# A change to a kernel

A Trainium2 kernel in Tile. Each change is traced through the code before it is run; then its result is given, and at the end why.

## The reference

~~~python
import math
import jax, jax.numpy as jnp
from jax import lax
import numpy as np
D_MODEL = 1024
BATCH = 1
SEQ = 1024
DEPTH = 1
HEAD_DIM = 64
POOL_WIDTH = D_MODEL // 4
POOL_WINDOWS = (2, 4, 8, 16)
POOL_GROUPS = len(POOL_WINDOWS)
POOL_GROUP_DIM = POOL_WIDTH // POOL_GROUPS
ATTN_WIDTH = D_MODEL - POOL_WIDTH
ATTN_HEADS = ATTN_WIDTH // HEAD_DIM
DILATION_CFG = ((128, 1), (512, 4), (2048, 16))
N_DIL = len(DILATION_CFG)
HEADS_PER_DIL = ATTN_HEADS // N_DIL
ATTN_OUT_WIDTH = HEADS_PER_DIL * HEAD_DIM
IN_PROJ_WIDTH = POOL_WIDTH + 3 * ATTN_WIDTH
OUT_PROJ_WIDTH = POOL_WIDTH + ATTN_OUT_WIDTH
ROT_DIM = HEAD_DIM // 4
ROPE_THETA = 500000.0
D_FF = 11 * D_MODEL // 4
CONV_WIDTH = 3
BLOCK = 128
NORM_EPS = 1e-6
N_MOD = 6
kernel_name = "hybrid_pool_dilated_attn_convffn_block"
def rms_norm(x, g):
    x32 = x.astype(jnp.float32)
    y = x32 * lax.rsqrt(jnp.mean(x32 * x32, axis=-1, keepdims=True) + NORM_EPS)
    return (y * g.astype(jnp.float32)).astype(x.dtype)
def partial_rope(t, cos, sin):
    half = ROT_DIM // 2
    t1 = t[..., :half]
    t2 = t[..., half:ROT_DIM]
    return jnp.concatenate(
        [t1 * cos - t2 * sin, t2 * cos + t1 * sin, t[..., ROT_DIM:]], axis=-1)
def causal_multiscale_pool(u, w_pool, b_pool, pool_scale):
    B, S, _ = u.shape
    u32 = u.astype(jnp.float32).reshape(B, S, POOL_GROUPS, POOL_GROUP_DIM)
    cs = jnp.cumsum(u32, axis=1)
    t = jnp.arange(S, dtype=jnp.float32)
    means = []
    for gi, w in enumerate(POOL_WINDOWS):
        csg = cs[:, :, gi]
        lagged = jnp.pad(csg[:, :S - w], ((0, 0), (w, 0), (0, 0)))
        count = jnp.minimum(t + 1.0, float(w))
        means.append((csg - lagged) / count[None, :, None])
    mixed = jnp.stack(means, axis=2) - u32
    y = jnp.einsum('bsgc,gcd->bsgd', mixed, w_pool.astype(jnp.float32)) + b_pool.astype(jnp.float32)
    return (y.reshape(B, S, POOL_WIDTH) * pool_scale.astype(jnp.float32)).astype(u.dtype)
def dilated_window_attention(q, k, v, window, dilation):
    B, S, H, hd = q.shape
    span = window // dilation
    assert span <= BLOCK
    chunk = dilation * BLOCK
    s_pad = -(-S // chunk) * chunk
    padw = ((0, 0), (0, s_pad - S), (0, 0), (0, 0))
    q, k, v = (jnp.pad(a.astype(jnp.float32), padw) for a in (q, k, v))
    nb = s_pad // chunk
    qb, kb, vb = (a.reshape(B, nb, BLOCK, dilation, H, hd) for a in (q, k, v))
    def with_prev(a):
        prev = jnp.pad(a[:, :-1], ((0, 0), (1, 0), (0, 0), (0, 0), (0, 0), (0, 0)))
        return jnp.concatenate([prev, a], axis=2)
    kk, vv = with_prev(kb), with_prev(vb)
    scores = jnp.einsum('bnirhd,bnjrhd->bnrhij', qb, kk)
    i = jnp.arange(BLOCK)[:, None]
    j = jnp.arange(2 * BLOCK)[None, :]
    n = jnp.arange(nb)[:, None, None]
    dist = BLOCK + i - j
    valid = (dist >= 0) & (dist <= span) & (n * BLOCK + j - BLOCK >= 0)
    scores = jnp.where(valid[None, :, None, None], scores, -jnp.inf)
    m = jnp.max(scores, axis=-1, keepdims=True)
    p = jnp.exp(scores - m)
    den = jnp.sum(p, axis=-1)
    o = jnp.einsum('bnrhij,bnjrhd->bnirhd', p, vv)
    den_t = jnp.moveaxis(den, -1, 2)
    lse_t = jnp.moveaxis(m[..., 0] + jnp.log(den), -1, 2)
    o = (o / den_t[..., None]).reshape(B, s_pad, H, hd)[:, :S]
    lse = lse_t.reshape(B, s_pad, H)[:, :S]
    return o, lse
def mixing_sublayer(h, cos, sin, w_in, w_pool, b_pool, pool_scale, w_out):
    B, S, _ = h.shape
    proj = h @ w_in
    u_pool = proj[..., :POOL_WIDTH]
    qkv = proj[..., POOL_WIDTH:].reshape(B, S, 3, ATTN_HEADS, HEAD_DIM)
    q = partial_rope(qkv[:, :, 0], cos, sin) * (HEAD_DIM ** -0.5)
    k = partial_rope(qkv[:, :, 1], cos, sin)
    v = qkv[:, :, 2]
    outs, lses = [], []
    for g, (window, dilation) in enumerate(DILATION_CFG):
        sl = slice(g * HEADS_PER_DIL, (g + 1) * HEADS_PER_DIL)
        o, l = dilated_window_attention(q[:, :, sl], k[:, :, sl], v[:, :, sl], window, dilation)
        outs.append(o)
        lses.append(l)
    alpha = jax.nn.softmax(jnp.stack(lses, axis=0), axis=0)
    attn = jnp.sum(alpha[..., None] * jnp.stack(outs, axis=0), axis=0)
    attn = attn.reshape(B, S, ATTN_OUT_WIDTH).astype(h.dtype)
    pool = causal_multiscale_pool(u_pool, w_pool, b_pool, pool_scale)
    return jnp.concatenate([pool, attn], axis=-1) @ w_out
def conv_ffn(h, w_up, conv_w, conv_b, w_down):
    S = h.shape[1]
    up = h @ w_up
    gate, val = up[..., :D_FF], up[..., D_FF:]
    gp = jnp.pad(gate, ((0, 0), (CONV_WIDTH - 1, 0), (0, 0)))
    gate = gp[:, 0:S] * conv_w[0] + gp[:, 1:S + 1] * conv_w[1] + gp[:, 2:S + 2] * conv_w[2] + conv_b
    return (jax.nn.gelu(gate, approximate=True) * val) @ w_down
def setup_inputs(seed: int = 0) -> dict:
    key = jax.random.key(seed)
    ks = jax.random.split(key, 20)
    f32 = jnp.float32
    nrm = lambda k, shape, s: jax.random.normal(k, shape, f32) * s
    L = DEPTH
    return {
        "x": nrm(ks[0], (BATCH, SEQ, D_MODEL), 1.0),
        "c": nrm(ks[1], (BATCH, D_MODEL), 1.0),
        "positions": jnp.broadcast_to(jnp.arange(SEQ, dtype=jnp.int32), (BATCH, SEQ)),
        "w_ada": nrm(ks[2], (L, D_MODEL, N_MOD * D_MODEL), D_MODEL ** -0.5),
        "b_ada": nrm(ks[3], (L, N_MOD * D_MODEL), 0.02),
        "g_pre_mix": 1.0 + nrm(ks[4], (L, D_MODEL), 0.05),
        "g_post_mix": 1.0 + nrm(ks[5], (L, D_MODEL), 0.05),
        "g_pre_ffn": 1.0 + nrm(ks[6], (L, D_MODEL), 0.05),
        "g_post_ffn": 1.0 + nrm(ks[7], (L, D_MODEL), 0.05),
        "w_in": nrm(ks[8], (L, D_MODEL, IN_PROJ_WIDTH), D_MODEL ** -0.5),
        "w_pool": nrm(ks[9], (L, POOL_GROUPS, POOL_GROUP_DIM, POOL_GROUP_DIM), POOL_GROUP_DIM ** -0.5),
        "b_pool": nrm(ks[10], (L, POOL_GROUPS, POOL_GROUP_DIM), 0.02),
        "pool_scale": 1.0 + nrm(ks[11], (L, POOL_WIDTH), 0.05),
        "w_out": nrm(ks[12], (L, OUT_PROJ_WIDTH, D_MODEL), OUT_PROJ_WIDTH ** -0.5),
        "w_up": nrm(ks[13], (L, D_MODEL, 2 * D_FF), D_MODEL ** -0.5),
        "conv_w": nrm(ks[14], (L, CONV_WIDTH, D_FF), CONV_WIDTH ** -0.5),
        "conv_b": nrm(ks[15], (L, D_FF), 0.02),
        "w_down": nrm(ks[16], (L, D_FF, D_MODEL), D_FF ** -0.5),
    }
def reference(x, c, positions, w_ada, b_ada, g_pre_mix, g_post_mix, g_pre_ffn, g_post_ffn,
              w_in, w_pool, b_pool, pool_scale, w_out, w_up, conv_w, conv_b, w_down):
    inv_freq = ROPE_THETA ** (-jnp.arange(0, ROT_DIM, 2, dtype=jnp.float32) / ROT_DIM)
    ang = positions.astype(jnp.float32)[..., None] * inv_freq
    cos = jnp.cos(ang)[:, :, None, :].astype(x.dtype)
    sin = jnp.sin(ang)[:, :, None, :].astype(x.dtype)
    c_act = jax.nn.silu(c)
    for l in range(DEPTH):
        mod = c_act @ w_ada[l] + b_ada[l]
        sh_m, sc_m, gt_m, sh_f, sc_f, gt_f = (t[:, None, :] for t in jnp.split(mod, N_MOD, axis=-1))
        h = rms_norm(x, g_pre_mix[l]) * (1.0 + sc_m) + sh_m
        y = mixing_sublayer(h, cos, sin, w_in[l], w_pool[l], b_pool[l], pool_scale[l], w_out[l])
        x = x + gt_m * rms_norm(y, g_post_mix[l])
        h = rms_norm(x, g_pre_ffn[l]) * (1.0 + sc_f) + sh_f
        y = conv_ffn(h, w_up[l], conv_w[l], conv_b[l], w_down[l])
        x = x + gt_f * rms_norm(y, g_post_ffn[l])
    return x
_drawn_inputs = setup_inputs
def setup_inputs(seed=0):
    import zlib
    import numpy as np
    out = dict(_drawn_inputs(seed))
    spreads = {}
    factors = {'b_pool': 5.37, 'conv_b': 7.711}
    for name, (base, spread) in spreads.items():
        noise = np.random.default_rng([zlib.crc32(name.encode()), seed]).standard_normal(out[name].shape)
        drawn = base * np.exp(spread * noise) if base else spread * noise
        out[name] = __import__('jax').numpy.asarray(drawn.astype(out[name].dtype))
    for name, factor in factors.items():
        out[name] = (out[name] * factor).astype(out[name].dtype)
    return out
~~~

## The kernel

This version passes the check below. Parts that the changes do not touch are left out, as marked.

~~~python
from contextlib import ExitStack
import numpy as np
import concourse.bass as bass
import concourse.tile as tile
from concourse import mybir
from concourse._compat import with_exitstack
F32 = mybir.dt.float32
F32R = mybir.dt.float32r
I32 = mybir.dt.int32
AF = mybir.ActivationFunctionType
ALU = mybir.AluOpType
P = 128
S = 1024
D = 1024
NT = S // P
NK = D // P
DFF = 2816
NC_FF = DFF // P
EPS = 1e-6
NEG = -1e30
HD = 64
UW = HD + 2
# ... lines 23 to 25 left out
def _two_pi_parts():
    rest, parts = 2.0 * np.pi, []
    for _ in range(4):
# ... lines 29 to 35 left out
def _layout():
    at = 0
    for name, n in (
        ("g_pre_mix", 8), ("g_post_mix", 8), ("g_pre_ffn", 8), ("g_post_ffn", 8), ("b_ada", 48), ("c", 8),
        ("b_pool", 2), ("pool_scale", 2), ("conv_b", NC_FF), ("conv_w0", NC_FF), ("conv_w1", NC_FF),
        ("conv_w2", NC_FF), ("freq", 8),
    ):
        COLS[name] = (at, at + n)
        at += n
    return at
NCOL = _layout()
CONST = {}
def _const_layout():
    at = 0
    for name, n in (("ident", P), ("invw", 2), ("invn", 32), ("band", 2 * P), ("pairs", P)):
        CONST[name] = (at, at + n)
        at += n
    return at
# ... lines 54 to 61 left out
SPL = 3
MU = 2
LAG_0 = 8
ON_ACT = ((4, 0), (6, 1))
MSPL = 6
MLAG = (20, 48)
SPACE = 3
AHEAD = 3
GATE_AT = 16
# ... lines 71 to 79 stand in the diff
LAG_QK, LAG_T, LAG_PV, LAG_AT, LAG_S, LAG_K, GAP = 9, 7, 4, 11, 16, 4, 4
@with_exitstack
def block_kernel(ctx: ExitStack, tc: tile.TileContext, x, pos, cols, rows, consts, w_ada_a, w_ada_b, w_in_u,
                 w_in_p, w_pool, w_out, w_up, w_down, out):
    nc = tc.nc
    cp = ctx.enter_context(tc.tile_pool(name="cp", bufs=1))
    sp = ctx.enter_context(tc.tile_pool(name="sp", bufs=2))
    rp = ctx.enter_context(tc.tile_pool(name="rp", bufs=2))
    r1 = ctx.enter_context(tc.tile_pool(name="r1", bufs=1))
    mr = [None]
    r2 = ctx.enter_context(tc.tile_pool(name="r2", bufs=1))
    wp = ctx.enter_context(tc.tile_pool(name="wp", bufs=6))
    pp = ctx.enter_context(tc.tile_pool(name="pp", bufs=1, space=bass.MemoryType.PSUM))
    PS = pp.tile([P, 8, 512], F32, name="PS")
    def bank(b, n=None):
        return PS[:, b, :] if n is None else PS[:, b, :n]
    def copy(eng, o, i):
        if eng is nc.scalar:
            nc.scalar.activation(o, i, AF.Copy)
        else:
            eng.tensor_copy(o, i)
    cst = cp.tile([P, NCONST], F32, name="cst")
    col = cp.tile([P, NCOL], F32, name="col")
    posi = cp.tile([P, NT], I32, name="posi")
    nc.sync.dma_start(col, cols)
# ... lines 105 to 108 left out
    def cl(name, j=None):
        a, b = COLS[name]
        return col[:, a:b] if j is None else col[:, a + j:a + j + 1]
    ident, band, pairs = cs("ident"), cs("band"), cs("pairs")
    one = cp.tile([P, 1], F32, name="one")
# ... lines 114 to 116 left out
    ones = onesr.bitcast(F32)
# ... lines 118 to 121 left out
        nc.scalar.activation(sd, ssq, AF.Sqrt, bias=epst, scale=scale)
# ... lines 123 to 138 left out
    def split(raw, wh, wl, hi_eng=None, lo_eng=None):
        copy(hi_eng or nc.scalar, wh, raw)
        (lo_eng or nc.vector).tensor_tensor(wl, raw, wh.bitcast(F32), ALU.subtract)
    def load_raw(src, n):
        raw = rp.tile([P, n], F32, name="raw", tag="raw")
        nc.sync.dma_start(raw, src)
        return raw
    def load_piece(src, n, lo_eng=None):
        raw = load_raw(src, n)
        wh = wp.tile([P, n], F32R, name="wh", tag="wh")
        wl = wp.tile([P, n], F32R, name="wl", tag="wl")
        split(raw, wh, wl, lo_eng=lo_eng)
        return wh, wl
    xv = x.rearrange("(t p) d -> p t d", p=P)
    def wide(name):
        parts = [r2.tile([P, 2, D], F32, name=f"{name}0", tag="r2a"), r2.tile([P, 2, D], F32, name=f"{name}1", tag="r2b"),
                 r2.tile([P, 4, D], F32, name=f"{name}2", tag="r2c")]
# ... lines 156 to 173 left out
    def unit_piece(u, j, lo_eng=None):
# ... lines 175 to 178 left out
        wh, wl = ws[k // 2]
# ... lines 180 to 201 left out
        nc.scalar.activation(cos, ang, AF.Sin, scale=0.5)
# ... lines 203 to 215 left out
    def evac(un, t, b):
        m, j = divmod(t, 2)
        if m not in un.qs:
            un.qs[m] = bq.tile([P, 2, 256], F32, name="qs", tag="qs", bufs=2)
        nc.scalar.activation(un.qs[m][:, j], PS[:, b, 0:256], AF.Copy)
        if un.g == 0:
            nc.vector.tensor_copy(un.V[:, t], PS[:, b, 256:384])
            return
        vs = bq.tile([P, P], F32, name="vs", tag="vs", bufs=3)
        nc.vector.tensor_copy(vs, PS[:, b, 256:384])
        if un.g == 1:
            dst = vscr[1].rearrange("(r n i) c -> n i r c", r=4, n=2)[t // 4, 32 * (t % 4):32 * (t % 4) + 32]
        else:
            dst = vscr[2].rearrange("(r i) c -> i r c", r=16)[8 * t:8 * t + 8]
        nc.sync.dma_start(dst, vs)
    def rope(un, m):
        q4 = un.qs[m].rearrange("p t (a d) -> p t a d", d=HD)
        t1, t2 = q4[:, :, :, 0:8], q4[:, :, :, 8:16]
# ... lines 234 to 243 left out
    with tc.tile_pool(name="st", bufs=2) as st:
        wa, raws = [], []
# ... lines 246 to 278 left out
                accs[kc] = st.tile([P, 2, 256], F32, name="acc", tag="acc", bufs=2)
# ... lines 280 to 323 left out
            wh = wp.tile([P, 768], F32R, name="wh", tag="wh")
            wl = wp.tile([P, 768], F32R, name="wl", tag="wl")
# ... lines 326 to 337 left out
        def h_chunk(kc):
            h32 = st.tile([P, NS * P], F32, name="h32", tag="h32")
            nc.scalar.activation(h32, PS[:, 6:8, :].rearrange("p a b -> p (a b)")[:, 0:NS * P], AF.Identity,
                                 bias=bcol[:, kc:kc + 1], scale=acol[:, kc:kc + 1])
# ... lines 342 to 345 left out
        with tc.manual_schedule(engines={ET.PE, ET.Activation, ET.DVE, ET.Pool}):
            order = START.split()
            at = [0]
# ... lines 349 to 397 left out
            l_rest(0, rest)
            for t in range(NS):
                if t == RT:
                    turn_rest(1)
                proj(7, 0, (t,))
                proj(7, 1, (t,))
                if t < 2:
                    evac(un, t, t)
            rope(un, 0)
# ... lines 407 to 423 stand in the diff
        acc = cp.tile([P, 512], F32, name="macc", tag="macc")
        for kb in range(8):
            raw = mr[0].tile([P, 512], F32, name="mraw", tag="mraw", bufs=2)
            nc.sync.dma_start(raw, w_ada_b[s, hf, kb])
            if kb == 0:
                nc.vector.tensor_scalar_mul(acc, raw, cact2[:, 0:1])
            else:
                nc.vector.scalar_tensor_tensor(acc, raw, cact2[:, kb:kb + 1], acc, op0=ALU.mult, op1=ALU.add)
        return acc
    def mod_row(s, brow, grow, o, mb, hf, later):
        acc = mod_acc(s, hf)
        sl = slice(hf * 512, (hf + 1) * 512)
        parts = []
        def parted():
            for name in ("mah", "mal"):
                parts.append(mr[0].tile([P, 512], F32R, name=name, tag="mraw", bufs=2))
            split(acc, *parts)
        def fin():
            for i in range(2):
                nc.tensor.matmul(bank(mb), onesr, parts.pop(0), start=i == 0, stop=i == 1)
            for r, op in ((brow, ALU.add), (grow, ALU.mult)):
                rw = mr[0].tile([P, 512], F32, name="mraw", tag="mraw", bufs=2)
                nc.sync.dma_start(rw, rows[r:r + 1, sl].to_broadcast([P, 512]))
                nc.vector.tensor_tensor(o[:, sl], bank(mb) if op == ALU.add else o[:, sl], rw, op)
        later(parted, True)
        later(fin)
    def mod_col(s, mb, hf, use, later):
        acc = mod_acc(s, hf)
        m = bank(mb)
        def fin():
            for i in range(4):
                nc.tensor.matmul(m[:, i:i + 1], acc[:, i * P:(i + 1) * P], ones[:, 0:1], start=True, stop=True)
            use(m[:, 0:4], slice(4 * hf, 4 * hf + 4))
        later(fin)
# ... lines 458 to 462 left out
    PAD = 16
    class Queue:
        def __init__(self):
            self.slot, self.tasks, self.n, self.flush = 0, [], 0, False
        def at(self, due, fn, ok=None):
            self.n += 1
            self.tasks.append((due, self.n, fn, ok))
        def after(self, lag, fn, ok=None):
            self.at(self.slot + lag, fn, ok)
        def run(self, everything=False):
            self.flush = everything
            while True:
                due = [x for x in sorted(self.tasks, key=lambda x: x[:2])
# ... lines 476 to 483 left out
    Q = Queue()
# ... lines 485 to 488 left out
    def y_part(t, hf, i):
        pb, c = y_bank(t), ORDER[i]
        wh, wl = wo[c]
        sl = slice(hf * 512, (hf + 1) * 512)
# ... lines 493 to 496 left out
    with tc.tile_pool(name="bp", bufs=1) as bp, tc.manual_schedule(engines={ET.PE}):
# ... lines 498 to 531 left out
        def project(un, prev):
# ... lines 533 to 538 left out
            if un.ui == 0:
                turned(0)
                for m in (1, 2):
                    mm(m + 5, 0, 4)
                    for t in range(2 * m, 2 * m + 2):
                        evac(un, t, t)
                    rope(un, m)
                    turned(m)
            for m in range(0 if un.ui else 3, 4):
                for t in range(2 * m, 2 * m + 2):
                    mm(t, 0 if un.ui else 4)
                    evac(un, t, t % 2)
                rope(un, m)
                turned(m)
        def attend(un, start, gap=GAP, blocks=range(NT)):
            for i, b in enumerate(blocks):
                need = 4 if un.g else b // 2 + 1
                Q.at(start + gap * i, lambda b=b: score(un, b),
                     lambda b=b, need=need: un.scored >= b and (Q.slot >= un.free or Q.flush) and (
                         un.turned > need or un.turned == need and (Q.slot >= un.ready or Q.flush)))
        def score(un, b):
# ... lines 560 to 565 left out
            U = bp.tile([P, 2, UW], F32, name="U", tag="U" if g else "U0", bufs=4)
            for h in range(2):
                hs = slice(64 * h, 64 * h + 64)
                nc.tensor.matmul(PS[:, 2 + h, 0:nk * P], qT[hs, b * P:(b + 1) * P], kT[hs, k0 * P:(b + 1) * P],
                                 start=True, stop=True)
            for h in range(2):
                nc.vector.tensor_tensor_reduce(out=pm[:, h, 0:nk * P], in0=PS[:, 2 + h, 0:nk * P], in1=mask,
                                               op0=ALU.add, op1=ALU.max, scale=1.0, scalar=-3e38,
                                               accum_out=U[:, h, HD:HD + 1])
            nm = bp.tile([P, 2], F32, name="nm", tag="nm", bufs=2)
            nc.vector.tensor_scalar_mul(nm, U[:, :, HD], -0.125)
# ... lines 577 to 585 stand in the diff
        def turn_p(un, b, pm, U, nk, k0):
            tbk = tbank()
            for h in range(2):
                for kb in range(nk):
                    i = h * nk + kb
                    nc.tensor.transpose(PS[:, tbk, i * P:(i + 1) * P], pm[:, h, kb * P:(kb + 1) * P], ident)
            pt = bp.tile([P, 512], F32, name="pt", tag="pt", bufs=2)
            copy(nc.scalar if b % 2 else nc.vector, pt[:, 0:2 * nk * P], bank(tbk, 2 * nk * P))
            Q.after(LAG_PV, lambda: weigh(un, b, pt, U, nk, k0))
        def weigh(un, b, pt, U, nk, k0):
            g = un.g
            for h in range(2):
                for kb in range(nk):
                    i = h * nk + kb
                    nc.tensor.matmul(PS[:, 6, h * HD:(h + 1) * HD], pt[:, i * P:(i + 1) * P],
                                     un.V[:, k0 + kb, h * HD:(h + 1) * HD], start=kb == 0, stop=kb == nk - 1)
            copy(nc.vector if b % 2 else nc.scalar, U[:, :, 0:HD], bank(6, P).rearrange("p (h d) -> p h d", h=2))
            if g == 0:
                merge(un.pr, b, U)
                return
            if g == 1:
                dst = uscr[1].rearrange("(n i r) c -> r n i c", n=2, r=4)[b // 2, b % 2]
            else:
                dst = uscr[2].rearrange("(i r) c -> r i c", r=16)[2 * b:2 * b + 2]
            nc.sync.dma_start(dst, U.rearrange("p h c -> p (h c)"))
        def merge(pr, b, U):
            us = [U]
            for g in (1, 2):
                R = bp.tile([P, 2, UW], F32, name="R", tag=f"R{g}", bufs=2)
                nc.sync.dma_start(R.rearrange("p h c -> p (h c)"), uscr[g][b * P:(b + 1) * P])
                us.append(R)
            sm = bp.tile([P, 3, 2], F32, name="sm", tag="sm", bufs=2)
            mx = bp.tile([P, 2], F32, name="mx", tag="mx", bufs=2)
            nc.vector.tensor_max(mx, us[1][:, :, HD], us[2][:, :, HD])
# ... lines 620 to 630 left out
            at = bp.tile([P, 2, HD], F32, name="at", tag="at", bufs=2)
# ... lines 632 to 637 left out
        def turn_a(pr, b, at):
# ... lines 639 to 641 left out
            sl = slice(b * P, (b + 1) * P)
# ... lines 643 to 652 left out
        def pool(c, w, u, lag):
            wh, wl = w
# ... lines 655 to 684 left out
            ch = r2.tile([P, 2, S], F32R, name=f"cat{c}", tag="r2a" if c else "r2b")
# ... lines 686 to 737 left out
    half = [P, 4, S // 2]
# ... lines 739 to 742 left out
    A = {n: [(0, a1[:, i, 0], a1[:, i, 1])] for i, n in enumerate(("11", "12"))}
# ... lines 744 to 748 left out
    if True:
# ... lines 750 to 764 left out
        def y_norm(t):
# ... lines 766 to 769 left out
            nc.vector.scalar_tensor_tensor(d["x1"], yv, d["q"][:, 1:2], gtg, op0=ALU.mult, op1=ALU.mult)
# ... lines 771 to 777 left out
        def x_norm(t):
            d = st8[t]
            r0, v = rsqrt_parts(d["q"][:, 2:3], d["sd"])
            nc.vector.tensor_scalar(d["xr"], d["x1"], r0, v, op0=ALU.mult, op1=ALU.mult)
# ... lines 782 to 788 left out
        def h_split(m, r):
            cols = slice((m % 2) * 256, (m % 2) * 256 + 256)
            dst = (a11, a12, a21, a22)[2 * (m // 2) + r][:, :, cols]
            for i in range(4):
                k = 4 * r + i
                nc.scalar.activation(dst[:, i], PS[:, 6 + i // 2, (i % 2) * 256:(i % 2) * 256 + 256], AF.Identity,
                                     bias=bcol2[:, k:k + 1], scale=acol2[:, k:k + 1])
            if m < 2:
                _, h, l = A["11" if r == 0 else "12"][0]
# ... lines 798 to 806 stand in the diff
                    return h[:, k - k0], l[:, k - k0]
# ... lines 808 to 821 stand in the diff
        TURNS = {(t, n): (m, r) for t, n, m, r in TURN_AT}
        up_load(0)
        up_load(1)
        with tc.manual_schedule(engines={ET.PE, ET.Activation, ET.DVE, ET.Pool}):
            def slot(key):
                if key in TURNS:
                    x_turn(*TURNS[key])
                    h_split(*TURNS[key])
# ... lines 830 to 836 left out
            root(cat[0][0][:, S - 1:S].bitcast(F32), scale=0.0)
            for t in range(3):
                y_mm(t, 6, 8)
                step(t)
            for t in range(3, NT):
                for n in range(8):
                    slot((t, n))
                    y_mm(t, n, n + 1)
                step(t)
# ... lines 846 to 855 stand in the diff
                        x_stats(NT - 1)
                        x_norm(NT - 1)
                        s1 = r2.tile([P, 2] + half[1:], F32R, name="s1", tag="r2c")
                        A["s1"] = [(0, s1[:, 0], s1[:, 1])]
                        SRC["s1"] = r2.tile(half, F32, name="s1t", tag="r2a")
                        pairs_of("s2")
                    wh, wl = (x[:, n * P:(n + 1) * P] for x in wu[c])
                    ah, al = side("11" if n < 4 else "12", n % 4)
                    o = bank(SLOTS[c][n // 4])
                    nc.tensor.matmul(o, wh, ah, start=n % 4 == 0, stop=False)
                    nc.tensor.matmul(o, wh, al, start=False, stop=False)
# ... lines 867 to 890 stand in the diff
            def first(c):
                if c >= NC_FF:
                    return
# ... lines 894 to 900 stand in the diff
                at[key] = 0
# ... lines 902 to 935 stand in the diff
        def new_raw():
            at["r"] += 1
            return pool_r[(at["r"] - 1) % len(pool_r)]
        def fetch(src):
            r, w = new_raw(), new_piece()
# ... lines 941 to 958 stand in the diff
            elif n == 6:
                total("t2", c, TR["t1", c], b22)
                key, src = "t2", t2r
            elif n in (1, 2):
                W[n, c] = fetch(w_up[c, :, n - 1])
                return
            elif n == 3:
                key, src = 3, b22
            elif n == 7:
                total("t3", c, b12, b22)
                key, src = "t3", TR["t3", c]
            else:
                if c == NC_FF - 1:
                    total("t4", c, t2r, b21)
# ... lines 973 to 1010 stand in the diff
            nc.vector.scalar_tensor_tensor(cv[:, 2:], g[:, :S - 2], cl("conv_w0", c), cv[:, 2:], op0=ALU.mult,
                                       op1=ALU.add)
            nc.scalar.activation(cv, cv, AF.Gelu_apprx_tanh)
        def gated(c, v):
            nc.vector.scalar_tensor_tensor(v, cv, -1.0, v, op0=ALU.mult, op1=ALU.mult)
            keep(c, c % 2, v[:, lo])
            if c % 2:
                keep(c, 2, v[:, hi])
        def keep(c, i, g):
            nc.sync.dma_start(gscr[c // 2, i], g)
        def act_sum(c, i):
# ... lines 1022 to 1028 stand in the diff
            one = []
            if c not in SKIP and done < NC_FF - 1:
                done += 1
                one = [done]
            ahead = [(n, k) for n in (2, 1) for k in one]
            old = [(4, c - 1)] * (c > 0)
            if c in SKIP or not ahead:
                steps += [(5, c), (6, c)] + old + [(3, c), (7, c)]
            else:
# ... lines 1038 to 1102 stand in the diff
            if i >= len(steps):
# ... lines 1104 to 1119 stand in the diff
            o = dbank(n, t)
            ts_ = slice(t * P, (t + 1) * P)
            for k in ks:
                (gh, gl), (wh, wl) = DW[n, k]
                nc.tensor.matmul(o, gh[:, ts_], wh, start=k == 0, stop=False)
                nc.tensor.matmul(o, gh[:, ts_], wl, start=False, stop=False)
                nc.tensor.matmul(o, gl[:, ts_], wh, start=False, stop=k == KD - 1)
        def y_half(T, hf, y):
            sl = slice(hf * 512, (hf + 1) * 512)
            nc.scalar.activation(cv[:, sl], y, AF.Square, accum_out=q2[:, T, hf:hf + 1])
            nc.vector.tensor_mul(y, y, gtf[:, sl])
        def y_end(T, ys, order):
            q = q2[:, T]
            xr = raw4[1][:, 2 * (T % 2):2 * (T % 2) + 2].rearrange("p a b -> p (a b)")
            nc.sync.dma_start(xr, x1v[:, T])
            a, b = order
            nc.vector.tensor_scalar(q[:, 2:3], q[:, b:b + 1], 1.0 / D, EPS, op0=ALU.mult, op1=ALU.add)
            sd = sp.tile([P, 1], F32, name="sd", tag="sm_sd")
            nc.scalar.activation(sd, q[:, a:a + 1], AF.Sqrt, bias=q[:, 2:3], scale=1.0 / D)
            r0, v = newton(sd, lambda v: nc.vector.tensor_scalar(v, q[:, a:a + 1], 1.0 / D, q[:, 2:3], op0=ALU.mult,
                                                                 op1=ALU.add))
            nc.vector.tensor_scalar_mul(q[:, 3:4], v, r0)
            for hf in order:
                sl = slice(hf * 512, (hf + 1) * 512)
                nc.vector.scalar_tensor_tensor(ys[hf], ys[hf], q[:, 3:4], xr[:, sl], op0=ALU.mult, op1=ALU.add)
                nc.sync.dma_start(out[T * P:(T + 1) * P, sl], ys[hf])
        def out_sum(n, t):
# ... lines 1147 to 1149 left out
            elif n == 2:
# ... lines 1151 to 1168 left out
        for i, (n, k) in enumerate(dq):
# ... lines 1170 to 1174 left out
            ks = range(k, KD) if n == DOWN[-1] and k == KD - ENDS else (k,)
# ... lines 1176 to 1179 left out
def _host(inputs):
# ... lines 1181 to 1184 left out
    cols = np.concatenate(
# ... lines 1186 to 1190 left out
    rows = np.concatenate([f["b_ada"][0].reshape(6, D), f["g_post_mix"], f["g_post_ffn"]], axis=0)
# ... lines 1192 to 1210 left out
    w_up = f["w_up"][0].reshape(2, 4, P, 2, NC_FF, P).transpose(4, 2, 3, 0, 1, 5).reshape(NC_FF, P, 4, 512)
# ... lines 1212 to 1217 left out
def kernel(**inputs):
# ... lines 1219 to 1222 left out
    for name, a in _host(inputs).items():
        a = np.ascontiguousarray(a)
        arrays[f"in_{name}_dram"] = a
        args.append(nc.dram_tensor(f"in_{name}_dram", a.shape, mybir.dt.from_np(a.dtype), kind="ExternalInput").ap())
    args.append(nc.dram_tensor("out_0_dram", (1, S, D), F32, kind="ExternalOutput").ap()[0])
# ... lines 1228 to 1231 left out
~~~

## The check

Each version is built for the chip and then run in the instruction-level simulator with its race detector on. The run must end, and the outputs must be finite and agree with the reference within bounds. A version can fail by a data race, a semaphore race, a deadlock, NaN or inf, wrong values, a read of memory that it has not written, or a refusal by the build. The simulator fills memory that was never written with NaN and refuses most reads of bytes that still belong to an earlier tile. Tile gives a tile its slot at its first write; tiles of one tag take their slots in the order in which the code first writes them, while other ready work may be reordered; a deadlock over slots is found when the kernel is built.

## Change 1, to the kernel above

~~~diff
--- before.py
+++ after.py
@@ -71,9 +71,8 @@
 SKIP = (0, 7, 14)
 LAST_4 = 0
 ENDS = 6
-T_FROM, T_EVERY = 2, 4
 S_LAG = 3
-AHEAD_D = 9
+AHEAD_D = 6
 LEAD = 6
 RAWS = 4
 SLOTS = ((2, 3), (4, 5), (0, 1), (6, 7))
@@ -407,17 +406,6 @@
             h32 = h_rest(1)
             l_rest(1, h32)
             nc.vector.tensor_copy(cact2, cact)
-    KD = NC_FF // 2
-    wscr = tc.dram_tile([KD, P, 4, 512], F32, name="wscr")
-    def down_sums(j, mark):
-        o = [wscr[j, :, i] for i in range(4)]
-        nc.sync.dma_start(wscr[j, 0:1, 0, 0:1], mark)
-        nc.sync.dma_start(wscr[j, 0:1, 2, 0:1], mark)
-        for h in range(2):
-            nc.sync.dma_start(wscr[j, :, 2 * h:2 * h + 2].rearrange("p a b -> p (a b)"), w_down[2 * j + h])
-        for i, src in ((0, w_down[2 * j, :, 512:]), (1, w_down[2 * j + 1, :, 512:]), (3, o[0]), (2, o[3])):
-            nc.gpsimd.dma_start(o[i], src, accum_op=ALU.add)
-    nsc = [0]
     cat = [None] * 4
     gtg = cp.tile([P, D], F32, name="gtg", tag="gtg")
     def mod_acc(s, hf):
@@ -577,9 +565,6 @@
             for h in range(2):
                 nc.scalar.activation(pm[:, h, 0:nk * P], pm[:, h, 0:nk * P], AF.Exp, bias=nm[:, h:h + 1],
                                      scale=0.125, accum_out=U[:, h, HD + 1:HD + 2])
-            if nsc[0] % T_EVERY == T_FROM and nsc[0] // T_EVERY < KD:
-                down_sums(nsc[0] // T_EVERY, U[0:1, 0, HD + 1:HD + 2])
-            nsc[0] += 1
             un.scored = b + 1
             un.free = Q.slot + SPACE
             Q.after(LAG_T, lambda: turn_p(un, b, pm, U, nk, k0))
@@ -798,9 +783,9 @@
                 split(dst, h[:, :, cols], l[:, :, cols])
         lo_t, hi_t, all_t = slice(0, 256), slice(256, 512), slice(0, 512)
         SRC = {"22": a22, "s2": a11, "s3": a21, "s4": a12}
-        def parts(name, cols):
-            for k, h, l in A[name]:
-                split(SRC[name][:, k:k + h.shape[1], cols], h[:, :, cols], l[:, :, cols])
+        def parts(name, cols, of=(0, 1), lo_eng=None):
+            for k, h, l in A[name][of[0]:of[-1] + 1]:
+                split(SRC[name][:, k:k + h.shape[1], cols], h[:, :, cols], l[:, :, cols], lo_eng=lo_eng)
         def side(name, k):
             for k0, h, l in reversed(A[name]):
                 if k >= k0:
@@ -808,14 +793,13 @@
         def pairs_of(name):
             tiles = [[wp.tile([P, 2, 512], F32R, name=name + x, tag="w" + x) for x in "hl"] for _ in range(2)]
             A[name] = [(2 * i, *t) for i, t in enumerate(tiles)]
-        def sums(cols):
+        def sums(cols, which):
             m11, m12, m21, m22, m1 = (x[:, :, cols] for x in (a11, a12, a21, a22, SRC["s1"]))
-            nc.vector.tensor_sub(m1, m22, m21)
-            nc.vector.tensor_sub(m21, m11, m21)
-            nc.vector.scalar_tensor_tensor(m11, m1, -1.0, m11, op0=ALU.mult, op1=ALU.subtract)
-            return m11, m12
-        def sum4(m11, m12):
-            nc.vector.scalar_tensor_tensor(m12, m11, -1.0, m12, op0=ALU.mult, op1=ALU.subtract)
+            for i in which:
+                eng, o, a, b, op = ((nc.vector, m1, m22, m21, ALU.subtract), (nc.vector, m11, m1, m11, ALU.add),
+                                    (nc.vector, m12, m11, m12, ALU.subtract),
+                                    (nc.vector if cols == lo_t else nc.gpsimd, m21, m11, m22, ALU.subtract))[i]
+                eng.tensor_tensor(o, a, b, op)
         wu = {}
         def up_load(c):
             wu[c] = load_piece(w_up[c, :, 0:2], 1024)
@@ -846,10 +830,20 @@
             for c in range(AHEAD + 1):
                 if c + 2 <= AHEAD:
                     up_load(c + 2)
+                if c == 2:
+                    raws = [rp.tile([P, 2, 512], F32, name="raws", tag="raw") for _ in range(2)]
+                    raws = [t[:, i] for t in raws for i in range(2)]
+                    for i in range(4):
+                        nc.sync.dma_start(raws[i], w_up[0, :, i])
+                    b11, b21, b12, b22 = raws
+                    t2r = cp.tile([P, 512], F32, name="t2r", tag="macc")
+                    for o, a, b in ((b11, b11, b12), (t2r, b11, b22), (b12, b12, b22), (b21, b21, t2r)):
+                        nc.gpsimd.tensor_tensor(o, a, b, ALU.add)
+                    p0 = r2.tile([P, 4, 512], F32R, name="p0", tag="r2b")
                 for n in range(8):
                     slot((8 + c, n))
                     if (8 + c, n) == TURN_AT[-2][:2]:
-                        sum4(*sums(lo_t))
+                        sums(lo_t, range(4))
                         parts("s1", lo_t)
                         parts("s2", lo_t)
                     if (8 + c, n) == LAST_X:
@@ -867,24 +861,21 @@
                     nc.tensor.matmul(o, wl, ah, start=False, stop=n % 4 == 3)
             mid.close()
             fp = ctx.enter_context(tc.tile_pool(name="fp", bufs=1))
-            p0 = [fp.tile([P, 2, 512], F32R, name=n, tag=n) for n in ("p0a", "p0b")]
-            raws = [rp.tile([P, 2, 512], F32, name="raws", tag="raw") for _ in range(2)]
-            rb4 = fp.tile(half, F32, name="rb4")
+            p1 = fp.tile([P, 2, 512], F32R, name="p1")
+            raw4 = [fp.tile(half, F32, name=f"rw{i}") for i in range(2)]
+            VV = [fp.tile([P, S], F32, name=f"VV{i}") for i in range(3)]
+            GG = fp.tile([P, 2, S], F32, name="GG")
             cv = fp.tile([P, S], F32, name="cv")
-            VV = [fp.tile([P, S], F32, name=f"VV{i}") for i in range(2)]
-            GG = fp.tile([P, 2, S], F32, name="GG")
             q2 = fp.tile([P, 8, 8], F32, name="q2")
-            raw4 = [fp.tile(half, F32, name="ra4"), rb4]
-            t2r = cp.tile([P, 512], F32, name="t2r", tag="macc")
             UU = cp.tile([P, 2, 512], F32, name="UU", tag="gtg")
-            nc.sync.dma_start(raw4[0], w_up[0])
-            raws = pool_r = [t[:, i] for t in raws for i in range(2)]
+            def load4(c):
+                if c < NC_FF:
+                    nc.sync.dma_start(raw4[c % 2], w_up[c])
+            load4(1)
+            load4(2)
+            ring = [(t[:, i], t[:, i + 1]) for t, i in ((p0, 0), (p0, 2), (p1, 0))]
             at = {"p": 0, "r": 0}
-            b11, b21, b12, b22 = (raw4[0][:, i] for i in range(4))
-            W, TR = {}, {}
-            def start_sum(n, o, a, b):
-                TR[n, 0] = o
-                nc.vector.tensor_tensor(o, a, b, ALU.add)
+            W, TR = {}, {("t4", 0): b21}
             def start_piece(n, src):
                 W[n, 0] = new_piece()
                 split(src, *W[n, 0])
@@ -894,7 +885,6 @@
                 a, b = (bank(x) for x in SLOTS[c % 4])
                 copy(nc.scalar, UU[:, c % 2], a)
                 nc.vector.tensor_add(GG[:, c % 2, 0:512], UU[:, c % 2], b)
-            ring = [(p0[i][:, 0], p0[i][:, 1]) for i in range(2)]
             def extend(of, key, new):
                 k = at[key] % len(of)
                 of[:] = new + of[k:] + of[:k]
@@ -902,34 +892,72 @@
             def new_piece():
                 at["p"] += 1
                 return ring[(at["p"] - 1) % len(ring)]
-            late = sums(hi_t)
+            USES = {1: ("11", 1, 0), 2: ("12", 2, 1), 3: ("s4", 3, 1), 4: ("22", "t4", 0), 5: ("s1", "t1", 1),
+                    6: ("s2", "t2", 0), 7: ("s3", "t3", 0)}
+            def product(n, c):
+                a, w, b = USES[n]
+                wh, wl = W.pop((w, c))
+                o = bank(LAST_4 if (n, c) == (4, NC_FF - 1) else SLOTS[c % 4][b])
+                for k in range(4):
+                    ks = slice(k * P, (k + 1) * P)
+                    ah, al = side(a, k)
+                    nc.tensor.matmul(o, wh[:, ks], ah, start=k == 0, stop=False)
+                    nc.tensor.matmul(o, wh[:, ks], al, start=False, stop=False)
+                    nc.tensor.matmul(o, wl[:, ks], ah, start=False, stop=k == 3)
+            lo, hi = slice(0, 512), slice(512, 1024)
+            def evac(n, c):
+                a, b = (bank(x) for x in SLOTS[c % 4])
+                u, v = UU[:, c % 2], VV[c % 3]
+                if n == 6:
+                    nc.vector.tensor_sub(u, u, a)
+                    nc.vector.tensor_add(v[:, hi], u, b)
+                elif n == 3:
+                    nc.vector.tensor_add(v[:, lo], v[:, hi], b)
+                elif n == 7:
+                    nc.vector.tensor_add(u, u, a)
+                    nc.vector.tensor_add(v[:, hi], v[:, hi], a)
+                elif n == 4:
+                    if c == NC_FF - 1:
+                        a = bank(LAST_4)
+                    g = GG[:, c % 2]
+                    nc.vector.tensor_add(g[:, hi], u, a)
+                    nc.scalar.activation(cv, g, AF.Identity, bias=cl("conv_b", c), scale=cl("conv_w2", c))
+                    LATER.append((0, lambda: taps(c, g)))
+                    LATER.append((1, lambda: gated(c, v)))
+            v, u = VV[0], UU[:, 0]
+            a, b = (bank(x) for x in SLOTS[0])
+            sums(hi_t, (0, 1))
+            start_piece("t1", b11)
             parts("s1", hi_t)
-            start_sum("t1", raws[0], b11, b12)
-            start_piece("t1", raws[0])
             first(0)
+            sums(hi_t, (2, 3))
             parts("s2", hi_t)
-            start_sum("t2", t2r, raws[0], b22)
             start_piece("t2", t2r)
-            sum4(*late)
+            product(5, 0)
+            start_piece(3, b22)
+            product(6, 0)
+            nc.vector.tensor_add(v[:, hi], u, b)
             pairs_of("s4")
             parts("s4", all_t)
+            nc.vector.tensor_sub(u, u, a)
+            nc.vector.tensor_sub(v[:, hi], v[:, hi], a)
+            product(3, 0)
             more = r1.tile(half, F32R, name="more", tag="rb2")
-            extend(ring, "p", [(more[:, 2 * i], more[:, 2 * i + 1]) for i in range(2)])
-            start_piece(3, b22)
+            ring[:] = [(more[:, 2 * i], more[:, 2 * i + 1]) for i in range(2)]
+            at["p"] = 0
+            start_piece("t3", b12)
             pairs_of("s3")
             parts("s3", all_t)
-            start_sum("t3", raws[1], b12, b22)
-            start_piece("t3", raws[1])
+            product(7, 0)
+            evac(3, 0)
+            first(1)
             A["22"] = [(0, *(r2.tile(half, F32R, name="b22", tag=t) for t in ("r2a", "r2b")))]
-            parts("22", all_t)
+            parts("22", all_t, lo_eng=nc.gpsimd)
             more = r1.tile([P, 8, 512], F32R, name="more", tag="rb0")
-            extend(ring, "p", [(more[:, 2 * i], more[:, 2 * i + 1]) for i in range(4)])
-            del ring[next(i for i, (h, _) in enumerate(ring) if h is W["t2", 0][0])]
-            VV.append(fp.tile([P, S], F32, name="VV2", tag="p0b"))
+            ring += [(more[:, 2 * i], more[:, 2 * i + 1]) for i in range(4)] + [(p1[:, 0], p1[:, 1])]
             s1g = cp.tile([P, 512], F32, name="s1g", tag="cst")
-            at["r"] = 2
-            gm_all = r1.tile(half, F32, name="gm", tag="rb1")
-            gm = [gm_all[:, i] for i in range(4)]
+            gm = r1.tile(half, F32, name="gm", tag="rb1")
+            pool_r = [b11, b12, b22, gm[:, 2], gm[:, 3], b21]
     gscr = tc.dram_tile([NC_FF // 2, 7, P, 512], F32, name="gscr")
     gtf_d = tc.dram_tile([1, D], F32, name="gtf_d")
     with tc.manual_schedule(engines={ET.PE, ET.Activation, ET.DVE, ET.Pool}):
@@ -941,18 +969,14 @@
             nc.sync.dma_start(r, src)
             split(r, *w)
             return w
-        def load4(c):
-            if c < NC_FF:
-                nc.sync.dma_start(raw4[c % 2], w_up[c])
         def total(n, c, a, b):
             t = TR[n, c] = t2r if n == "t2" else new_raw()
             nc.gpsimd.tensor_tensor(t, a, b, ALU.add)
         def prep(n, c):
             b11, b21, b12, b22 = (raw4[c % 2][:, i] for i in range(4))
             if n == 5:
-                if c:
+                if c > 1:
                     total("t4", c - 1, t2r, raw4[(c - 1) % 2][:, 1])
-                if c:
                     load4(c + 1)
                 total("t1", c, b11, b12)
                 key, src = "t1", TR["t1", c]
@@ -973,38 +997,6 @@
                 key, src = "t4", TR["t4", c]
             W[key, c] = new_piece()
             split(src, *W[key, c])
-        USES = {1: ("11", 1, 0), 2: ("12", 2, 1), 3: ("s4", 3, 1), 4: ("22", "t4", 0), 5: ("s1", "t1", 1),
-                6: ("s2", "t2", 0), 7: ("s3", "t3", 0)}
-        def product(n, c):
-            a, w, b = USES[n]
-            wh, wl = W.pop((w, c))
-            o = bank(LAST_4 if (n, c) == (4, NC_FF - 1) else SLOTS[c % 4][b])
-            for k in range(4):
-                ks = slice(k * P, (k + 1) * P)
-                ah, al = side(a, k)
-                nc.tensor.matmul(o, wh[:, ks], ah, start=k == 0, stop=False)
-                nc.tensor.matmul(o, wh[:, ks], al, start=False, stop=False)
-                nc.tensor.matmul(o, wl[:, ks], ah, start=False, stop=k == 3)
-        lo, hi = slice(0, 512), slice(512, 1024)
-        def evac(n, c):
-            a, b = (bank(x) for x in SLOTS[c % 4])
-            u, v = UU[:, c % 2], VV[c % 3]
-            if n == 6:
-                nc.vector.tensor_add(u, u, a)
-                nc.vector.tensor_add(v[:, hi], u, b)
-            elif n == 3:
-                nc.vector.tensor_add(v[:, lo], v[:, hi], b)
-            elif n == 7:
-                nc.vector.tensor_add(u, u, a)
-                nc.vector.tensor_add(v[:, hi], v[:, hi], a)
-            elif n == 4:
-                if c == NC_FF - 1:
-                    a = bank(LAST_4)
-                g = GG[:, c % 2]
-                nc.vector.tensor_add(g[:, hi], u, a)
-                nc.scalar.activation(cv, g, AF.Identity, bias=cl("conv_b", c), scale=cl("conv_w2", c))
-                LATER.append((0, lambda: taps(c, g)))
-                LATER.append((1, lambda: gated(c, v)))
         def taps(c, g):
             nc.vector.scalar_tensor_tensor(cv[:, 1:], g[:, :S - 1], cl("conv_w1", c), cv[:, 1:], op0=ALU.mult,
                                        op1=ALU.add)
@@ -1022,7 +1014,7 @@
             g0, g1 = VV[(c - 1) % 3], VV[c % 3]
             o, a, b, op = ((s1g, g1[:, hi], g0[:, hi], ALU.subtract), (g0[:, hi], g0[:, lo], g0[:, hi], ALU.subtract),
                            (g0[:, lo], s1g, g0[:, lo], ALU.add), (g1[:, lo], g0[:, lo], g1[:, lo], ALU.subtract))[i]
-            nc.gpsimd.tensor_tensor(o, a, b, op)
+            nc.vector.tensor_tensor(o, a, b, op)
             keep(c, (3, 5, 4, 6)[i], o)
         steps, done, FIRST = [], AHEAD, {}
         for c in range(NC_FF):
@@ -1038,65 +1030,96 @@
                 steps += [(5, c)] + old + [(6, c)] + ahead + [(3, c), (7, c)]
             FIRST[len(steps) - 3 + (len(ahead) == 0)] = c + 1
         steps.append((4, NC_FF - 1))
-        def gate_acc(hf, kb, c):
-            raw, acc = gm[kb % 2], gm[2]
-            if kb == 0:
-                nc.vector.tensor_copy(gm_all[:, 0:3, 0:1], UU[:, c % 2, None, 0:1].to_broadcast([P, 3, 1]))
+        def gate_acc(hf, kb):
+            raw, acc = gm[:, 0], gm[:, 1]
             nc.sync.dma_start(raw, w_ada_b[3, hf, kb])
             if kb == 0:
                 nc.vector.tensor_scalar_mul(acc, raw, cact2[:, 0:1])
             else:
                 nc.vector.scalar_tensor_tensor(acc, raw, cact2[:, kb:kb + 1], acc, op0=ALU.mult, op1=ALU.add)
+            if kb == 7:
+                nc.sync.dma_start(raw[0:1], rows[5:6, hf * 512:(hf + 1) * 512])
         def gate_sum(hf, c):
             o = bank(SLOTS[(c + 2) % 4][1])
-            nc.tensor.matmul(o, ones, gm[2], start=True, stop=True)
-            row, sl = gm[3][0:1], slice(hf * 512, (hf + 1) * 512)
-            for i in range(2):
-                nc.sync.dma_start(gm[i][0:1], rows[5 + 2 * i:6 + 2 * i, sl])
-            nc.vector.tensor_tensor(row, o[0:1], gm[0][0:1], ALU.add)
-            nc.vector.scalar_tensor_tensor(row, row, -1.0 if hf else 1.0, gm[1][0:1], op0=ALU.mult, op1=ALU.mult)
-            nc.sync.dma_start(gtf_d[:, sl], row)
+            nc.tensor.matmul(o, ones, gm[:, 1], start=True, stop=True)
+            row, g, sl = gm[0:1, 0], gm[0:1, 1], slice(hf * 512, (hf + 1) * 512)
+            nc.sync.dma_start(g, rows[7:8, sl])
+            nc.vector.tensor_tensor(row, o[0:1], row, ALU.add)
+            def fin():
+                nc.vector.scalar_tensor_tensor(row, row, -1.0 if hf else 1.0, g, op0=ALU.mult, op1=ALU.mult)
+                nc.sync.dma_start(gtf_d[:, sl], row)
+            LATER.append((2, fin))
         EXTRA, LATER = {}, []
         for hf, c in ((0, GATE_AT), (1, GATE_AT + 3)):
             i = steps.index((5, c))
             EXTRA.setdefault(i, []).append(lambda hf=hf, c=c: gate_sum(hf, c))
             for kb in range(8):
-                EXTRA.setdefault(i - 14 + kb, []).append(lambda hf=hf, kb=kb, c=c: gate_acc(hf, kb, c))
+                EXTRA.setdefault(i - 14 + kb, []).append(lambda hf=hf, kb=kb: gate_acc(hf, kb))
         for j in range(NC_FF // 2):
             i4 = steps.index((4, 2 * j + 1))
             for i in range(4):
                 EXTRA.setdefault(i4 + S_LAG + i, []).append(lambda j=j, i=i: act_sum(2 * j + 1, i))
         DOWN = (1, 2, 6, 5, 3, 7, 4)
+        KD = NC_FF // 2
         dq = [(n, k) for n in DOWN for k in range(KD)]
-        DW = {}
+        DW, R1, R2 = {}, [], []
+        def load_down(dst, k, i, j):
+            nc.sync.dma_start(dst, w_down[2 * k + i, :, j * 512:(j + 1) * 512])
         def prep_down(i):
-            if i < len(dq):
-                n, k = dq[i]
-                w = {1: (0, 0), 2: (1, 0), 3: (1, 1), 5: 0, 7: 1, 4: 2, 6: 3}[n]
-                src = wscr[k, :, w] if n > 3 else w_down[2 * k + w[0], :, w[1] * 512:(w[1] + 1) * 512]
-                DW[n, k] = fetch(gscr[k, {1: 0, 2: 1, 3: 6, 4: 2, 5: 3, 6: 4, 7: 5}[n]]), fetch(src)
+            if i >= len(dq):
+                return
+            n, k = dq[i]
+            act = fetch(gscr[k, {1: 0, 2: 1, 3: 6, 4: 2, 5: 3, 6: 4, 7: 5}[n]])
+            w = new_piece()
+            if n == 5:
+                raw = R1[k]
+            elif n == 6:
+                raw = R2[k]
+                load_down(raw, k, 1, 1)
+                nc.gpsimd.tensor_tensor(raw, raw, R1[k], ALU.add)
+            else:
+                r = raw = new_raw()
+                load_down(r, k, *{1: (0, 0), 2: (1, 0), 3: (1, 1), 4: (1, 0), 7: (1, 1)}[n])
+                if n in (1, 7):
+                    load_down(R1[k], k, 0, 1)
+                    nc.gpsimd.tensor_tensor(R1[k], R1[k], r, ALU.add)
+                    raw = r if n == 1 else R1[k]
+                elif n == 4:
+                    nc.gpsimd.tensor_tensor(r, r, R2[k], ALU.add)
+            split(raw, *w)
+            DW[n, k] = act, w
+        ready = [4]
+        def prep_up(to):
+            while ready[0] < min(to, len(steps)):
+                prep(*steps[ready[0]])
+                ready[0] += 1
+        prep_up(5)
+        evac(7, 0)
+        prep_up(6)
         for i, (n, c) in enumerate(steps):
+            if i < 4:
+                continue
             for f in EXTRA.get(i, ()):
                 f()
-            if i == 0:
-                load4(1)
-                for k in range(4, LEAD):
-                    prep(*steps[k])
-            if i + LEAD < len(steps):
-                prep(*steps[i + LEAD])
-            else:
-                if len(pool_r) == RAWS:
-                    extend(pool_r, "r", [raw4[0][:, j] for j in range(4)])
-                    last = r1.tile([P, 16, 512], F32R, name="last", tag="ra")
-                    extend(ring, "p", [(last[:, 2 * i], last[:, 2 * i + 1]) for i in range(8)])
-                prep_down(i + LEAD - len(steps))
-            for d, f in LATER:
-                if d == 0:
-                    f()
+            prep_up(i + 1 + min(LEAD, i - 2))
+            left = len(steps) - i
+            if left <= 5:
+                if not R1:
+                    R = r1.tile([P, 16, 512], F32, name="R1", tag="ra")
+                    R1 += [R[:, j] for j in range(KD)]
+                    extend(pool_r, "r", [raw4[0][:, j] for j in range(4)] + [R[:, j] for j in range(KD, 16)])
+                for j in {5: (0, 1), 4: (2,), 3: (3,), 1: (4,)}.get(left, ()):
+                    prep_down(j)
+            due = [f for d, f in LATER if d == 0]
             LATER[:] = [(d - 1, f) for d, f in LATER if d]
+            for f in due:
+                f()
             product(n, c)
             evac(n, c)
             first(FIRST.get(i, NC_FF))
+            if (n, c) == (5, NC_FF - 1):
+                more = r2.tile([P, 8, 512], F32R, name="tail", tag="r2c")
+                extend(ring, "p", [(more[:, 2 * j], more[:, 2 * j + 1]) for j in range(4)])
         for d, f in LATER:
             f()
         for i in sorted(EXTRA):
@@ -1104,16 +1127,17 @@
                 for f in EXTRA[i]:
                     f()
     with tc.manual_schedule(engines={ET.PE}):
-        ready = LEAD
-        for t, n in (("r2a", 2), ("r2b", 2), ("r2c", 4)):
-            t = r2.tile([P, 2 * n, 512], F32R, name="tail", tag=t)
-            extend(ring, "p", [(t[:, 2 * i], t[:, 2 * i + 1]) for i in range(n)])
+        ready = 5
+        more = [r2.tile([P, 4, 512], F32R, name="tail", tag=t) for t in ("r2a", "r2b")]
+        extend(ring, "p", [(t[:, 2 * i], t[:, 2 * i + 1]) for t in more for i in range(2)])
         gtf = VV[1]
         nc.sync.dma_start(gtf, gtf_d.to_broadcast([P, D]))
         O = {}
         for n in ("u", "11", "12", "22"):
             ts_ = [wp.tile([P, 2, 512], F32, name="o" + n, tag=t) for t in ("wh", "wl")]
             O[n] = [ts_[i // 2][:, i % 2] for i in range(4)]
+        more = [wp.tile([P, 2, 512], F32, name="R2", tag=t) for t in ("wh", "wl") for _ in range(2)]
+        R2 += [t[:, i] for t in more for i in range(2)] + [GG[:, i // 2, (i % 2) * 512:(i % 2) * 512 + 512] for i in range(3)]
         def dbank(n, t):
             return bank(((6, 7, 2, 3), (0, 1, 4, 5))[DOWN.index(n) % 2][t])
         def down(n, t, ks):
~~~

### Trace

1. Hunks in order.
 - Constants: T_FROM and T_EVERY go, AHEAD_D 9 to 6.
 - `down_sums`, `wscr`, `nsc` and the call after the Exp go.
 - `parts` gains `of` and `lo_eng`; `sums` is four selectable ops, and a11 changes sign.
 - At c == 2: `raws` (tag raw), t2r (macc) and p0 (r2b) are taken, and the T sums run on Pool.
 - fp: p1, raw4, three VV, GG, cv, q2. The ring is p0, p0, p1.
 - `product` and `evac` move up, and the four steps of column 0 are written by hand.
 - The raw pool becomes six entries. `load4` moves up, and the t4 guard in `prep` becomes c > 1.
 - `act_sum` moves to DVE. The gate uses gm[:,0] and gm[:,1].
 - `prep_down` forms its sums in R1 (tag ra), R2 (wp and GG) and, for n=4, in a raw entry. The tails r2c, r2a, r2b extend the ring.

2. Is anything of the removed parts still read? `wscr` was read only in `prep_down`, now rewritten. `KD` is redefined before `dq`, and `down` runs later. `nsc` has no printed reader. Tile generates the waits, so none is left behind by hand.

3. Activation sums. Before: m1 = a22-a21, a21 = a11-a21, a11 = -(m1+a11), a12 = -a11new-a12 = (m1+a11old)-a12. After: m1 is the same, a11 = m1+a11, a12 = a11new-a12 is the same, and a21 = a11new-a22 = a11-a21, the same. Only s2 is negated. Product 6 uses s2, and its evacuation is now `tensor_sub(u, u, a)`, so u keeps its value. In the hi half, ops 0 and 1 run first and op 3 reads the new a11, whose s2 split comes after without altering a11. Values agree for both halves.

4. T sums for column 0. `raws` flattens to b11, b21, b12, b22 = w_up[0,:,0..3], the order of raw4. The Pool ops give b11 := b11+b12 (t1); t2r := t1+b22; b12 := b12+b22 (t3); b21 := b21+t2 (t4). Before: t1 = b11+b12, t2 = t1+b22, t3 = b12+b22, t4 = t2+b21. These match, and b22 stays raw for piece 3. All operands are SBUF and fp32, legal for GpSimd. Tag raw has two slots; the last `up_load` is at c = 1 (argument 3), so no later load competes.

5. Does p0 in r2b collide with A["22"], which takes r2a and r2b? p0 is first written by `start_piece("t1")` and read last by product(5,0) and product(6,0), both emitted before `parts("22")`. The r2a tile SRC["s1"] is last read in `parts("s1", hi_t)`, since sums 2 and 3 do not touch m1. No cycle of slots arises.

6. Column 0 by hand, SLOTS[0] = (2,3). first(0) reads both. Product 5 writes bank 3, product 6 writes bank 2. v.hi = u+bank3; u -= bank2; v.hi -= bank2, giving u-M6+M5 as `evac(6)` would. Product 3 writes bank 3 after that read; product 7 writes bank 2 after both subtractions. evac(3,0) sets v.lo = v.hi+bank3 before evac(7,0) alters v.hi. The DVE adds have one PSUM input each. `W` keys t1, t2, 3, t3 are filled before each pop.

7. The steps from index 4. c=0 gives (5,0),(6,0),(3,0),(7,0); c=1 gives (5,1),(4,0),(6,1),(2,4),(1,4),(3,1),(7,1). FIRST[2]=1 is replaced by the explicit `first(1)`. prep(5,1) skips the t4 total, and TR["t4",0] = b21 is read at prep(4,0). pool_r hands out b11, b12, b22, gm2, gm3, then b21 at prep(5,2), after prep(4,0) has read it. load4(2) is issued once, ahead of the loop, since prep(5,1) skips its load4 as well. load4(3), at prep(5,2), follows the total that reads raw4[1] and all preps of column 1 that read raw4[1].

8. Ring depth: rb2 gives 2, rb0 gives 4, p1 gives 1, so 7. The limit i+1+min(6,i-2) keeps at most steps i..i+6, seven pieces. The t3 piece took entry 0, and the next entries are free: p1 held piece 3, used by product(3,0). It fits exactly.

9. The tail. The last six steps are (5,21),(6,21),(4,20),(3,21),(7,21),(4,21). (1,21) and (2,21) end in column 20, so if tag ra holds their operands it is free at left 5; the line that allocates it is left out, but the old code took ra one step earlier. After (5,21), s1 in r2c is done and four pieces come in front. prep_down(0),(1) use them; (2) takes the pieces of (7,20),(5,21); (3) those of (6,21),(4,20), both multiplied by then; (4) at left 1 those of (3,21),(7,21). All consumed.

10. Down phase: the ring is 7+4+4 = 15. Steps i..i+6 need 14. The merged end needs (4,5)..(4,10), 12 pieces and a lead of 5. The loop lines are left out, so the exact lead cannot be seen, but 6 covers both ways of counting.

11. Down sums. Old: t1 = w00+w01, t3 = w01+w11, t2 = w11+t1, t4 = w10+t2. New: n=1 forms R1 = w01+w00; n=6 R2 = w11+R1; n=5 R1; n=3 loads w11; n=7 reloads R1 = w01 and adds w11; n=4 adds w10 to R2. The order 1,2,6,5,3,7,4 keeps R1 until after 5. R1 has 11 of 16 slices, the other five join the raw pool; R2 has 8+3 = 11. wp tags wh and wl: O takes 4 each, R2 2 each, six bufs. GG's last printed reader is `taps`. Whether the omitted part of `out_sum` stores in GG cannot be seen.

12. Gate: kb 7 reads raw, then the bias row lands in gm[0:1,0]. The matmul reads gm[:,1] before g overwrites it. `fin` runs two steps later; gate_acc(1,0) comes seven steps after gate_sum(0). The raw pool uses only gm 2 and 3. The values hold.

13. act_sum timing at SKIP 14: for c=13 op 2 precedes evac(6,15), op 3 at one step later reads only g0.lo, which evac(3,15) writes at base+5. The move to DVE changes no order. `s1g` is read before the next pair.

14. Space: fp is 4+16+12+8+4 KiB plus q2; before 8+8+4+8+8+8 plus q2. Both are 44 KiB plus q2.

15. No fault was found in the printed lines. The riskiest new access is the ring reuse at the tail, closed by the `{5: (0, 1), 4: (2,), 3: (3,), 1: (4,)}` schedule against the order of steps. The remaining doubt is GG as R2 beside the omitted `out_sum` lines. The forecast is a pass.

Verdict before the run: it passes the check (chance of passing: 81 in 100).

### Result

The version passed the check. It also gave the right result on a Trainium2 chip.

## Why change 1 passed

A near version gave wrong values:

~~~text
output 0 (1, 1024, 1024): relative error 4.633e-01 (under 2e-2 is asked for); farthest at (0, 605, 543): 2.3535845279693604 for -6.650769233703613
~~~

From that version to this one:

~~~diff
--- before.py
+++ after.py
@@ -930,9 +930,9 @@
             start_piece("t1", b11)
             parts("s1", hi_t)
+            first(0)
             sums(hi_t, (2, 3))
             parts("s2", hi_t)
             start_piece("t2", t2r)
             product(5, 0)
-            first(0)
             start_piece(3, b22)
             product(6, 0)
@@ -1103,10 +1103,12 @@
                 f()
             prep_up(i + 1 + min(LEAD, i - 2))
-            if i + LEAD >= len(steps):
+            left = len(steps) - i
+            if left <= 5:
                 if not R1:
                     R = r1.tile([P, 16, 512], F32, name="R1", tag="ra")
                     R1 += [R[:, j] for j in range(KD)]
                     extend(pool_r, "r", [raw4[0][:, j] for j in range(4)] + [R[:, j] for j in range(KD, 16)])
-                prep_down(i + LEAD - len(steps))
+                for j in {5: (0, 1), 4: (2,), 3: (3,), 1: (4,)}.get(left, ()):
+                    prep_down(j)
             due = [f for d, f in LATER if d == 0]
             LATER[:] = [(d - 1, f) for d, f in LATER if d]
@@ -1126,5 +1128,5 @@
                     f()
     with tc.manual_schedule(engines={ET.PE}):
-        ready = LEAD
+        ready = 5
         more = [r2.tile([P, 4, 512], F32R, name="tail", tag=t) for t in ("r2a", "r2b")]
         extend(ring, "p", [(t[:, 2 * i], t[:, 2 * i + 1]) for t in more for i in range(2)])
~~~

The easiest place to break is the reuse of the seven-entry `ring` in the last six steps. At six steps left, it holds the pieces of (5,21), (6,21), (4,20), (3,21), (7,21) and (4,21), with one entry free. The near version called `prep_down(0)` there, which takes two entries. The second held t1 of column 21, and `product(5, 21)` came later. Its `prep_down(4)` and `prep_down(5)` likewise took the pieces of (7,21) and (4,21) before their products, and the first piece of down job 0. The passing version starts at `left <= 5`, after `extend` has put four r2c pieces in front, and takes `{5: (0, 1), 4: (2,), 3: (3,), 1: (4,)}`. Each reused piece has been multiplied.

The near version also ran `product(5, 0)` before `first(0)`. That product writes bank 3 with `start=k == 0`, while `first(0)` reads bank 3 for `GG[:, c % 2, 0:512]`. Now `first(0)` comes first.

Tile derives its waits from the accesses as they are written, so an overwrite in program order gives finite wrong values, not a race. The message names only an error of 4.633e-01, farthest at row 605. `first(0)` alone spoils columns 0 to 511 of the gate, and the convolution in `taps` carries that only to 513, so row 605 likely shows the ring fault. Neither fault was run alone.

The trace in hindsight. The forecast was right, and its reasons cover the real risks. Step 9 decided it, with the ring depth of seven from step 8; recounting gives the same entries. Step 6 has the bank order, but does not single out `first(0)` before product 5.

Step 2 is false in one point. Step 2 says "`wscr` was read only in `prep_down`"; the removed `down_sums` also read it, through the sources `o[0]` and `o[3]`. This is harmless, as both readers are replaced.

Step 10 rested on left-out loop lines for the lead, step 11 left the omitted part of `out_sum` open, and step 9 assumed what tag ra holds. The pass settles that these did no harm in this run.

To carry over. When a hand-written ring of buffers feeds two phases, list which step's piece each entry holds at every hand-over, and check that its product comes before the next `new_piece` that returns it. When one iteration is unrolled by hand, check that each bank is read out before the product that restarts it.
